# A change to a kernel

A Trainium2 kernel in raw Bass. Each change is traced through the code before it is run; then its result is given, and at the end why.

## The inputs

From the reference program:

~~~python
D_MODEL = 1024
BATCH = 1
SEQ = 256
DEPTH = 1
GRID_W = 64
CTX_LEN = 256
NA_HEAD_DIM = 64
N_NA_HEADS = (D_MODEL // 2) // NA_HEAD_DIM
NA_WIDTH = N_NA_HEADS * NA_HEAD_DIM
NA_WIN_H = 8
NA_WIN_W = 16
NA_QBLOCK_W = 16
NA_KSPAN_W = NA_QBLOCK_W + NA_WIN_W
ROPE_BASE = 10000.0
HG_DK = 128
HG_DV = 128
N_HG_HEADS = (D_MODEL // 2) // HG_DV
HG_KEY_WIDTH = N_HG_HEADS * HG_DK
HG_WIDTH = N_HG_HEADS * HG_DV
HG_CHUNK = 32
MIX_WIDTH = NA_WIDTH + HG_WIDTH
IN_COLS = 3 * NA_WIDTH + 3 * HG_KEY_WIDTH + 2 * HG_WIDTH
N_EXPERTS = 16
EC_CAPACITY_FACTOR = 2
D_EXPERT = ((8 * D_MODEL // 3 + 63) // 64) * 64
RMS_EPS = 1e-6
DEPTH_2 = 2
EPS = 1e-6
A_HEADS = 4
A_HEAD_DIM = 128
A_WIDTH = A_HEADS * A_HEAD_DIM
SHORT_CONV_W = 5
DELTA_CHUNK = 64
B_Q_HEADS = 8
B_KV_HEADS = 2
B_HEAD_DIM = 64
B_GROUP = B_Q_HEADS // B_KV_HEADS
B_WIDTH = B_Q_HEADS * B_HEAD_DIM
B_KV_WIDTH = B_KV_HEADS * B_HEAD_DIM
ROPE_AXIS_PAIRS = B_HEAD_DIM // 4
ROPE_THETA = 10000.0
Q_BLOCK = 128
def setup_inputs(seed=0):
    out = dict(first_inputs(seed))
    for name, value in second_inputs(seed + 1).items():
        if name != "x":
            out[name + "_2"] = value
    return out
def setup_inputs(seed=0):
    import zlib
    import numpy as np
    out = dict(_drawn_inputs(seed))
    spreads = {}
    factors = {'g_post2': 3.549,
     'na_rpb': 2.743,
     'g_mix_post_2': 3.069,
     'g_ffn_post_2': 3.176,
     'hyb_out_norm_2': 3.691,
     'hyb_q_norm_2': 8.0,
     'hyb_k_norm_2': 8.0,
     'conf_b_in_2': 8.0,
     'conf_dw_b_2': 6.138,
     'conf_ln_g_2': 3.679,
     'conf_ln_b_2': 22.199,
     'conf_b_out_2': 6.683}
    for name, (base, spread) in spreads.items():
        noise = np.random.default_rng([zlib.crc32(name.encode()), seed]).standard_normal(out[name].shape)
        drawn = base * np.exp(spread * noise) if base else spread * noise
        out[name] = jnp.asarray(drawn.astype(out[name].dtype))
    for name, factor in factors.items():
        out[name] = (out[name] * factor).astype(out[name].dtype)
    return out
~~~

## The kernel

This version passes the check below. Parts that the changes do not touch are left out, as marked.

~~~python
import numpy as np
import concourse.bass as bass
from concourse import mybir
from contextlib import ExitStack
LAST_STAGE = 99
F32 = mybir.dt.float32
U32 = mybir.dt.uint32
ALU = mybir.AluOpType
ACT = mybir.ActivationFunctionType
AX = mybir.AxisListType
P = 128
D = 1024
KT = D // P
SEQ = 256
TT = SEQ // P
HALF = 512
# ... lines 17 to 33 left out
N_LEVELS = 6
# ... lines 35 to 37 left out
def constants():
# ... lines 39 to 54 left out
    for k in range(N_LEVELS):
        w = 1 << k
        m = (a // (2 * w) == b // (2 * w)) & (a // w % 2 == 1) & (b // w % 2 == 0)
        parts[f"level{k}_0"] = m
        parts[f"level{k}_1"] = m.T
    tok = np.arange(SEQ)
    freq = (10000.0 ** (-np.arange(16, dtype=np.float32) / 16)).astype(np.float32)
    rows = (tok // 64).astype(np.float32)[:, None] * freq
    cols = (tok % 64).astype(np.float32)[:, None] * freq
    cos = np.concatenate([np.cos(rows)] * 2 + [np.cos(cols)] * 2, 1)
    sin = np.concatenate([-np.sin(rows), np.sin(rows), -np.sin(cols), np.sin(cols)], 1)
# ... lines 66 to 72 left out
    at, places = 0, {}
# ... lines 74 to 84 left out
    at, places = 0, {}
# ... lines 86 to 90 left out
ROW_AT, N_ROWS = places_of(ROWS)
def program(nc, T, out):
    ctx = ExitStack()
    with ctx:
# ... lines 95 to 101 left out
        rows = sb("rows", N_ROWS)
# ... lines 103 to 107 left out
        A = sb("arena", 23552)
# ... lines 109 to 118 left out
        def const(name):
            at, n = CONST_AT[name]
            return consts[:, at:at + n]
# ... lines 122 to 124 left out
        def row(name):
            at, n = ROW_AT[name]
            return rows[:, at:at + n]
        def R(at, n):
            return A[:, at:at + n]
# ... lines 130 to 144 left out
        class Line:
            def __init__(self, eng, own):
                self.eng, self.own, self.n, self.given, self.had = eng, S(own), 0, {}, {}
            def run(self, ins):
                ins.then_inc(self.own, 1)
                self.n += 1
                self.eng.wait_ge(self.own, self.n)
            def give(self, ins, tag):
                ins.then_inc(S(tag), 1)
                self.given[tag] = self.given.get(tag, 0) + 1
                self.eng.wait_ge(S(tag), self.given[tag])
            def need(self, tag, times=1, by=1):
                self.had[tag] = self.had.get(tag, 0) + times
                self.eng.wait_ge(S(tag), self.had[tag] * by)
            def need_load(self, tag, times=1):
                self.need(tag, times, 16)
            def take(self, tag):
                b, n = place[tag]
                self.eng.wait_ge(bank_filled[b], n + 1)
                return psum[:, b, :]
            def filled(self, tag):
                b, n = place[tag]
                self.eng.wait_ge(bank_filled[b], n + 1)
            def ready(self, tag):
                b, n = place[tag]
                self.eng.wait_ge(bank_drained[b], n + 1)
            def drain(self, ins, tag):
                b, n = place[tag]
                ins.then_inc(bank_drained[b], 1)
                self.eng.wait_ge(bank_drained[b], n + 1)
# ... lines 175 to 185 left out
        QL, KL, VL, ZG, QB, BKV = 4096, 5120, 7168, 9216, 10240, 11264
# ... lines 187 to 191 left out
        DL, DT_, DTT, DN, DC = E0, E0 + 1024, E0 + 2048, E0 + 3072, E0 + 4096
        VBG, KBG, UU, WW = E0 + 5120, E0 + 6144, E0 + 7168, E0 + 8192
        KTL, QDD, INT = E0 + 9216, E0 + 10240, E0 + 11264
# ... lines 195 to 200 left out
        def G_STATE(d):
            return R(TMPD if d == 0 else VL + 1024, HALF)
        DELTA_PASSES = [(1, 0), (1, 1), (0, 0), (0, 1)]
        def sm(at, n):
            return small[:, at:at + n]
        @block.tensor
        def _(pe):
# ... lines 208 to 220 left out
            def mm(o, lhsT, rhs, start, stop, done=None, signal=None, frees=None):
# ... lines 222 to 227 left out
                elif signal is not None:
                    m.then_inc(S(signal), 1)
                elif frees is not None:
# ... lines 231 to 233 left out
            def transpose(o, i, done=None):
                m = nc.tensor.transpose(o, i, const("ident")[0:i.shape[0], 0:i.shape[0]])
# ... lines 236 to 245 left out
            def modulation(tag, cname):
# ... lines 247 to 259 left out
                if tag == "mod1":
                    line.need_load("consts_loaded")
                for j in range(4):
                    b = fill((tag, "cols", j))
                    for m in range(12):
                        mm(b[:, 2 * m:2 * m + 2], R(MR + m * P, P)[32 * j:32 * j + 2, :],
                           const("ident")[32 * j:32 * j + 2, 32 * j:32 * j + 2], start=True, stop=True,
                           done=(tag, "cols", j) if m == 11 else None)
                for g in range(2):
                    for h in range(2):
                        j, off = divmod(2 * D + g * 3 * D + h * HALF, MODQ)
                        b = fill((tag, "gate", g, h))
                        mm(b, const("first")[32 * j:32 * j + 2, :], R(MR + off, HALF)[32 * j:32 * j + 2, :],
# ... lines 273 to 345 left out
            modulation("mod1", "c1")
# ... lines 347 to 398 left out
            for d in range(2):
                for t in range(TT):
                    b = fill(("hgc", d, t))
                    whole = (1 - t if d == 0 else t)
                    mm(b, const("after" if d == 0 else "before"), ZC(d, t), True, not whole,
                       done=None if whole else ("hgc", d, t))
                    if whole:
                        mm(b, const("ones"), ZC(d, 1 - t), False, True, done=("hgc", d, t))
            b = fill("decay")
            for d in range(2):
                for t in range(TT):
                    for h in range(HG_HEADS):
                        at = ((d * 2 + t) * 4 + h) * 4
                        mm(b[:, at:at + 4], ZL(d, t)[:, h * P:(h + 1) * P], const("chunk32"), True, True,
# ... lines 413 to 421 left out
            for d in range(2):
                for t in range(TT):
                    for kind in ("pre32", "suf32"):
                        b = fill(("hg", kind, d, t))
                        mm(b, const(f"{kind}_{d}"), ZL(d, t), True, True, done=("hg", kind, d, t))
# ... lines 427 to 495 left out
            for e in range(0, N_EXPERTS, 2):
                b = fill(("posb", e))
                for i in range(2):
                    mm(b[:, i * 256:(i + 1) * 256], const("ident")[0:16, e + i:e + i + 1].to_broadcast([16, P]),
# ... lines 500 to 615 left out
            b = fill("gsums")
            b1 = fill("gsums1")
            for t in range(4):
                for d in range(2):
                    at = t * 8 + d * 4
                    g = sm(64 + at, 4)
                    mm(b[:, at:at + 4], const(f"pre64_{d}"), g, True, True)
                    mm(b[:, 32 + at:36 + at], const(f"suf64_{d}"), g, True, True)
            for n in range(2):
                for t in range(4):
                    o = (b[:, 64 + t * 8:72 + t * 8], b1[:, t * 8:t * 8 + 8])[n]
                    mm(o, const("ones")[64 * n:64 * n + 64, :], sm(64 + t * 8, 8)[64 * n:64 * n + 64, :],
                       True, True, done=("gsums", "gsums1")[n] if t == 3 else None)
            line.need("qk_l2")
            for seg, d in DELTA_PASSES:
                lat = seg == 0
                if d == 0:
                    for t in range(TT):
                        tt = seg * 2 + t
                        transpose4(("kT", seg, t), [R(KL + tt * HALF + h * P, P) for h in range(4)])
                        if lat:
                            transpose4(("qTd", t), [R(QL + t * HALF + h * P, P) for h in range(4)])
                    for t in range(TT):
                        line.ready(("kT", seg, t))
                        if lat:
                            line.ready(("qTd", t))
                for t in range(TT):
                    line.need("gtri")
                    b = fill(("dec", seg, d, t))
                    for h in range(4):
                        mm(b[:, h * P:(h + 1) * P], R(DN + t * HALF + h * P, P), const(f"suf64_{d}"), True, True,
                           done=("dec", seg, d, t) if h == 3 else None)
                    b = fill(("gram", seg, d, t))
                    for h in range(4):
                        kt = R(KTT + t * HALF + h * P, P)
                        mm(b[:, h * P:(h + 1) * P], kt, kt, True, True, done=("gram", seg, d, t) if h == 3 else None)
                if lat:
                    for t in range(TT):
                        line.need("gtri2")
                        b = fill(("decT", d, t))
                        for h in range(4):
                            mm(b[:, h * P:(h + 1) * P], R(DC + t * HALF + h * P, P), const(f"pre64_{d}"), True, True,
                               done=("decT", d, t) if h == 3 else None)
                        b = fill(("kq", d, t))
                        for h in range(4):
                            mm(b[:, h * P:(h + 1) * P], R(KTT + t * HALF + h * P, P), R(QTT + t * HALF + h * P, P),
                               True, True, done=("kq", d, t) if h == 3 else None)
                        line.need("qd_ready")
                        transpose4(("qdT", d, t), [R(DTT + t * HALF + h * P, P) for h in range(4)])
                for lv in range(N_LEVELS):
                    for t in range(TT):
                        line.need("c_ready")
                        b = fill(("n1", seg, d, lv, t))
                        for h in range(4):
                            rhs = const("ident") if lv == 0 else R(DTT + t * HALF + h * P, P)
                            mm(b[:, h * P:(h + 1) * P], R(DC + t * HALF + h * P, P), rhs, True, True,
                               done=("n1", seg, d, lv, t) if h == 3 else None)
                    if lv == 0:
                        continue
                    for t in range(TT):
                        line.ready(("n1", seg, d, lv, t))
                        if lv < N_LEVELS - 1:
                            b = fill(("tct", seg, d, lv, t))
                            for h in range(4):
                                mm(b[:, h * P:(h + 1) * P], R(DN + t * HALF + h * P, P), R(DT_ + t * HALF + h * P, P),
                                   True, True, done=("tct", seg, d, lv, t) if h == 3 else None)
                        b = fill(("tctT", seg, d, lv, t))
# ... lines 683 to 688 stand in the diff
                    b = fill(("u", seg, d, t))
                    for h in range(4):
                        mm(b[:, h * P:(h + 1) * P], R(DTT + t * HALF + h * P, P), R(VBG + t * HALF + h * P, P),
                           True, True, done=("u", seg, d, t) if h == 3 else None)
                    b = fill(("w", seg, d, t))
                    for h in range(4):
                        mm(b[:, h * P:(h + 1) * P], R(KBG + t * HALF + h * P, P), R(DTT + t * HALF + h * P, P),
                           True, True, done=("w", seg, d, t) if h == 3 else None)
                for t in range(TT):
                    line.ready(("u", seg, d, t))
                    line.ready(("w", seg, d, t))
                    if lat:
                        line.ready(("qdT", d, t))
                for i in range(4):
                    t, n = divmod(i if d == 0 else 3 - i, 2)
                    r = slice(64 * n, 64 * n + 64)
                    st = R(SST + i % 2 * HALF, HALF)
                    if i == 0:
                        line.need("d_state")
                    else:
                        line.ready(("dkv", seg, d, i - 1))
                    b = fill(("ws", seg, d, i))
                    for h in range(4):
                        mm(b[r, h * P:(h + 1) * P], R(WW + t * HALF + h * P + 64 * n, 64), st[:, h * P:(h + 1) * P],
                           True, True, done=("ws", seg, d, i) if h == 3 else None)
                    if lat:
                        if d == 0 and n == 0:
                            fill(("dlo", t), bank=6 + t)
                        o = psum[:, 6 + t, :]
                        for h in range(4):
                            mm(o[r, h * P:(h + 1) * P], R(QDD + t * HALF + h * P + 64 * n, 64),
                               st[:, h * P:(h + 1) * P], d == 0 and h == 0, False)
                    line.ready(("ws", seg, d, i))
                    b = fill(("dkv", seg, d, i))
                    for h in range(4):
                        mm(b[:, h * P:(h + 1) * P], R(KTL + t * HALF + h * P, P)[r, :],
                           R(VNW + h * P, P)[r, :], True, True, done=("dkv", seg, d, i) if h == 3 else None)
# ... lines 726 to 754 left out
            for name, at, ready in (("mean", CV, "conf_mean_in"), ("var", SQ, "conf_var_in")):
                line.need(ready)
                b = fill(("conf", name))
                for k in range(KT):
                    mm(b[:, 0:256], const("ones"), R(at + k * 256, 256), start=(k == 0), stop=(k == 7),
# ... lines 760 to 775 left out
        def _(v):
            line = Line(v, "dve_own")
            run, give, need, take, drain = line.run, line.give, line.need, line.take, line.drain
            def bc(a, shape):
                return a.to_broadcast(shape)
# ... lines 781 to 839 left out
            def rope(a, c, s, n_heads, tmp):
# ... lines 841 to 843 left out
                for r in range(2):
                    run(v.tensor_tensor(tv[:, :, :, r, :], av[:, :, :, 1 - r, :],
                                        bc(sv[:, :, r, :].unsqueeze(1), [P, n_heads, 2, 16]), ALU.mult))
                a3 = a.rearrange("p (h e) -> p h e", h=n_heads)
                run(v.tensor_tensor(a3, a3, bc(c.unsqueeze(1), [P, n_heads, HEAD]), ALU.mult))
                return v.tensor_tensor(a, a, tmp, ALU.add)
            def attention(tag, bias, o_tag, outs):
                n = TT * 8
                for i in range(n + 2):
# ... lines 853 to 858 left out
                    if i >= 2:
                        j = i - 2
                        ps = take((tag, "pT", j))
                        if j >= 2:
# ... lines 863 to 865 left out
                            else:
                                line.filled((o_tag, jt))
                        drain(v.tensor_copy(R((WT if bias else WT2) + j % 2 * HALF, HALF), ps), (tag, "pT", j))
                        if j % 8 == 7:
# ... lines 870 to 872 left out
                            drain(v.tensor_tensor(outs[jt].rearrange("p (h e) -> p h e", h=8),
                                                  ps.rearrange("p (h e) -> p h e", h=8),
                                                  bc(sm(616 + jt * 8, 8).unsqueeze(2), [P, 8, HEAD]), ALU.mult),
# ... lines 876 to 887 left out
            line.need_load("rows_loaded")
            line.need_load("mb_loaded", 2)
            modulation("mod1", "g_pre1", "g_pre2", True)
# ... lines 891 to 895 left out
            line.filled(("x1", 1, 1))
# ... lines 897 to 906 left out
            for t in range(TT):
                line.filled(("qT", t))
            for which in range(2):
                for t in range(TT):
                    a = R(PL + which * D + t * HALF, HALF)
                    ins = rope(a, const(f"cos{t}"), const(f"sin{t}"), NA_HEADS, R(WP, HALF))
# ... lines 913 to 954 left out
            for d in range(2):
                for t in range(TT):
# ... lines 957 to 959 left out
                    mask = bc(const(f"pre32_{d}").bitcast(U32).unsqueeze(1), [P, 4, P])
                    drain(v.copy_predicated(am, mask, take(tag).rearrange("p (h c) -> p h c", h=4)), tag)
            line.ready("decay")
            for i in range(7):
                for d in range(2):
# ... lines 965 to 969 left out
                    run(v.tensor_tensor(new.rearrange("p (h e) -> p h e", h=4), old.rearrange("p (h e) -> p h e", h=4),
                                        bc(dec, [P, 4, P]), ALU.mult))
                    drain(v.tensor_tensor(new, new, take(("hgkv", i, d)), ALU.add), ("hgkv", i, d))
            def readout(o_tag, squares, gain, gate_tag, gate, outs):
# ... lines 974 to 977 left out
                for t in range(TT):
                    o3 = outs[t].rearrange("p (h e) -> p h e", h=4)
                    tag = (o_tag, t)
                    drain(v.tensor_tensor(o3, take(tag).rearrange("p (h e) -> p h e", h=4),
                                          bc(sm(724 + 4 * t, 4).unsqueeze(2), [P, 4, P]), ALU.mult), tag)
                    run(v.tensor_tensor(o3, o3, bc(gain.unsqueeze(1), [P, 4, P]), ALU.mult))
# ... lines 984 to 994 left out
                    drain(v.tensor_copy(dst, ps.rearrange("p (k n) -> p k n", k=4)), (tag, "T", t, 0))
# ... lines 996 to 1030 left out
            for t in range(TT):
                give(v.tensor_tensor(R(SEL + t * HALF, HALF).rearrange("p (e s) -> p e s", e=16),
                                     bc(const("iota").unsqueeze(1), [P, 16, CAP]),
                                     bc(sm(48 + t * 16, 16).unsqueeze(2), [P, 16, CAP]), ALU.is_equal), "sel")
            for e in range(0, N_EXPERTS, 2):
                drain(v.tensor_scalar(R(SALL + e * 256, 512), take(("posb", e)), const("slot"), None, ALU.is_equal),
# ... lines 1037 to 1073 left out
            line.filled(("x3", 1, 1))
# ... lines 1075 to 1077 left out
            line.filled(("ctx2", 1, 1))
# ... lines 1079 to 1082 left out
            for ff in range(12):
# ... lines 1084 to 1087 left out
                if ff >= 2:
                    line.filled(("qkvT", ff - 2))
# ... lines 1090 to 1117 left out
            for t in range(TT):
                q = R(QB + t * HALF, HALF)
                q3 = q.rearrange("p (h e) -> p h e", h=8)
                run(v.tensor_tensor(q3, q3, bc(sm(576 + 8 * t, 8).unsqueeze(2), [P, 8, HEAD]), ALU.mult))
                run(v.tensor_tensor(q3, q3, bc(row("q_norm").unsqueeze(1), [P, 8, HEAD]), ALU.mult))
                run(rope(q, const(f"cos{t}"), const(f"sin{t}"), 8, tmp))
                give(v.tensor_scalar(q, q, HEAD ** -0.5, None, ALU.mult), "qb_ready")
            for t in range(4):
                k = R(BKV + t * 272 + 16, P)
                k3 = k.rearrange("p (h e) -> p h e", h=2)
                run(v.tensor_tensor(k3, k3, bc(sm(592 + 2 * t, 2).unsqueeze(2), [P, 2, HEAD]), ALU.mult))
                run(v.tensor_tensor(k3, k3, bc(row("k_norm").unsqueeze(1), [P, 2, HEAD]), ALU.mult))
                if t < 2:
                    run(rope(k, const(f"cos{t}"), const(f"sin{t}"), 2, tmp[:, 0:P]))
                dup = R(KDUP + t * 256, 256).rearrange("p (h r e) -> p h r e", h=2, r=2)
                give(v.tensor_copy(dup, bc(k3.unsqueeze(2), [P, 2, 2, HEAD])), "kb_ready")
# ... lines 1134 to 1136 left out
                return sm(at, 32).rearrange("p (t n) -> p t n", t=4)
            run(v.tensor_tensor(s4(64), x8, bc(row("dt_bias").unsqueeze(1), [P, 4, 8]), ALU.add))
            run(v.tensor_scalar(s4(96), s4(64), -1.0, None, ALU.mult))
            run(v.tensor_tensor(s4(96), s4(96), s4(64), ALU.min))
            give(v.tensor_scalar(s4(64), s4(64), 0.0, None, ALU.max), "soft_in")
            need("soft_exp")
            give(v.tensor_scalar(sm(96, 32), sm(96, 32), 1.0, None, ALU.add), "soft_one")
            need("soft_ln")
            run(v.tensor_tensor(sm(64, 32), sm(64, 32), sm(96, 32), ALU.add))
            run(v.tensor_tensor(s4(64), s4(64), bc(sm(160, 8).unsqueeze(1), [P, 4, 8]), ALU.mult))
            give(v.tensor_scalar(sm(64, 32), sm(64, 32), -1.0, None, ALU.mult), "gb_ready")
            attention("gq", False, "gqo", [R(QB + t * HALF, HALF) for t in range(TT)])
            if LAST_STAGE < 11:
                return
            groups = [R(QL + t * HALF, HALF) for t in range(2)] + [R(KL + t * HALF, HALF) for t in range(4)]
            for i, a in enumerate(groups):
                run(v.tensor_tensor(R(TMPD, HALF), a, a, ALU.mult))
                heads_ss(R(TMPD, HALF), 4, P, 716 + 4 * i)
            rms_scale(24, 1.0, 716, 576)
            run(v.tensor_scalar(sm(576, 8), sm(576, 8), P ** -0.5, None, ALU.mult))
            for i, a in enumerate(groups):
                a3 = a.rearrange("p (h e) -> p h e", h=4)
                ins = v.tensor_tensor(a3, a3, bc(sm(576 + 4 * i, 4).unsqueeze(2), [P, 4, P]), ALU.mult)
                if i < 5:
                    run(ins)
                else:
                    give(ins, "qk_l2")
            line.ready("gsums1")
            for seg, d in DELTA_PASSES:
                lat = seg == 0
                if d == 0:
                    for t in range(TT):
                        drain(v.tensor_copy(R(KTT + t * HALF, HALF), take(("kT", seg, t))), ("kT", seg, t))
                        if lat:
                            drain(v.tensor_copy(R(QTT + t * HALF, HALF), take(("qTd", t))), ("qTd", t))
                def per_head(vec):
                    return bc(vec.unsqueeze(2), [P, 4, P])
                def h3(at):
# ... lines 1175 to 1195 stand in the diff
                    for t in range(TT):
                        at = t * 8 + d * 4
                        give(v.tensor_tensor(h3(DC + t * HALF), bc(const(f"suf64_{d}").unsqueeze(1), [P, 4, P]),
                                             per_head(sm(64 + at, 4)), ALU.mult), "gtri2")
                        line.ready(("decT", d, t))
                        tag = ("kq", d, t)
                        run(v.tensor_tensor(h3(INT + t * HALF), h3(INT + t * HALF),
                                            bc(const(f"pre64_{d}").unsqueeze(1), [P, 4, P]), ALU.mult))
                        drain(v.tensor_tensor(R(INT + t * HALF, HALF), R(INT + t * HALF, HALF), take(tag), ALU.mult), tag)
                        give(v.tensor_tensor(h3(DTT + t * HALF), h3(QL + t * HALF), per_head(sm(256 + at, 4)), ALU.mult),
                             "qd_ready")
                        tag = ("qdT", d, t)
# ... lines 1208 to 1225 stand in the diff
                        ps = take(tb)
                        if lv < N_LEVELS - 1:
                            drain(v.tensor_tensor(R(DT_ + t * HALF, HALF), R(DT_ + t * HALF, HALF), take(ta),
                                                  ALU.subtract), ta)
# ... lines 1230 to 1236 stand in the diff
                    give(v.tensor_copy(R(SST, HALF), G_STATE(d)), "d_state")
                for i in range(4):
                    t, n = divmod(i if d == 0 else 3 - i, 2)
                    r = slice(64 * n, 64 * n + 64)
                    old, new = R(SST + i % 2 * HALF, HALF), R(SST + (1 - i % 2) * HALF, HALF)
                    if lat and i >= 1:
                        if (d, i) == (1, 2):
                            line.filled(("dlo", 1))
                        else:
                            need("o_added")
                    tag = ("ws", seg, d, i)
                    drain(v.tensor_tensor(R(VNW, HALF)[r, :], R(UU + t * HALF, HALF)[r, :], take(tag)[r, :],
                                          ALU.subtract), tag)
                    el = sm(320 + n * 32 + (seg * 2 + t) * 8 + d * 4, 4)
                    run(v.tensor_tensor(new.rearrange("p (h e) -> p h e", h=4), old.rearrange("p (h e) -> p h e", h=4),
                                        per_head(el), ALU.mult))
                    tag = ("dkv", seg, d, i)
                    dst = G_STATE(d) if seg == 1 and i == 3 else new
                    drain(v.tensor_tensor(dst, new, take(tag), ALU.add), tag)
                if lat and d == 0:
                    need("o_added")
            readout("dlo", [R(DL + t * HALF, HALF) for t in range(TT)], row("out_norm"), "z_gate",
                    [R(ZG + t * HALF, HALF) for t in range(TT)],
                    [R(E0 + 1024 + t * HALF, HALF) for t in range(TT)])
            if LAST_STAGE < 12:
                return
            mix_T("out2")
            post(fetch_rows(lambda t, c: ("out2", c, t), YF), YF, ZTF, 0)
            normalise(X, YF)
            modulated_T("f0", 8, 24, 0, XT, 256, 0)
            ffn(0)
            post(fetch_rows(lambda t, c: ("ffd0", t, c), YF), YF, ZTF, 1)
            if LAST_STAGE < 13:
                return
            give(v.memset(R(MB, MODQ), 0.0), "mb_zeroed")
            line.need_load("mb_loaded", 2)
            modulation("mod2_1", "g_mix1", "g_ffn1", False)
# ... lines 1274 to 1309 left out
            give(v.tensor_tensor(cv3, cv3, bc(mu.unsqueeze(1), [P, KT, 256]), ALU.subtract), "centred")
# ... lines 1311 to 1313 left out
            give(v.tensor_tensor(cv3, cv3, bc(r_.unsqueeze(1), [P, KT, 256]), ALU.mult), "ln_in")
# ... lines 1315 to 1321 left out
        def _(a):
# ... lines 1323 to 1345 left out
            def attention(tag, wp):
                for i in range(16):
                    need("row_max")
                    ps = take((tag, i))
                    if i >= 2:
                        line.filled((tag, "pT", i - 2))
# ... lines 1352 to 1359 left out
            def mix_T(tag):
                for t in range(TT):
                    ps = take((tag, "T", t, 1))
                    dst = R(XT + 1024, 1024).rearrange("p (k n) -> p k n", k=4)[:, :, t * P:(t + 1) * P]
                    drain(a.copy(dst, ps.rearrange("p (k n) -> p k n", k=4)), (tag, "T", t, 1))
# ... lines 1365 to 1369 left out
            line.need_load("rows_loaded")
# ... lines 1371 to 1377 left out
            for i, c in enumerate((1, 2, 4, 5, 6)):
                for t in range(2, 4):
                    tag = ("in1", c, t)
                    drain(a.copy(R(PC + i * D + (t - 2) * HALF, HALF), take(tag)), tag)
            if LAST_STAGE < 3:
                return
            for t in range(TT):
                for tag, which in ((("qT", t), 0), (("kcT", t), 1)):
                    dst = R(XT + which * 1024, 1024).rearrange("p (i n) -> p i n", i=4)[:, :, t * P:(t + 1) * P]
                    drain(a.copy(dst, take(tag).rearrange("p (i n) -> p i n", i=4)), tag)
            for t in range(TT):
                for tag, which in ((("qrT", t), 2), (("krT", t), 3)):
                    dst = R(XT + which * 1024, 1024).rearrange("p (i n) -> p i n", i=4)[:, :, t * P:(t + 1) * P]
                    drain(a.copy(dst, take(tag).rearrange("p (i n) -> p i n", i=4)), tag)
# ... lines 1392 to 1424 left out
            for d in range(2):
                for t in range(TT):
                    for which, at in ((0, QDT), (1, KDT)):
                        tag = ("hgT", which, d, t)
                        drain(a.copy(R(at + (2 * d + t) * HALF, HALF), take(tag)), tag)
# ... lines 1430 to 1447 left out
            for e in range(N_EXPERTS):
# ... lines 1449 to 1453 left out
                if e:
                    line.filled(("comb", e - 1, 1, 1))
                for half in range(2):
                    tag = ("y", e, half)
                    drain(a.copy(R(YS + half * HALF, HALF), take(tag)), tag)
# ... lines 1459 to 1469 left out
            for ff in range(13):
                if ff < 12:
# ... lines 1472 to 1474 left out
                    drain(a.copy(dst, take(tag).rearrange("p (s n) -> p s n", s=2)[:, 0:n, :]), tag)
                if ff >= 1:
                    f = ff - 1
                    need("conv_sum")
                    co = R(COUT + f % 2 * HALF, SEQ if f < 4 else HALF)
                    give(a.activation(co, co, ACT.Silu), "conv_done")
                    tag = ("qkvT", f)
                    ps = take(tag)
                    kind, h = divmod(f, 4)
                    base, tiles = ((QL, 2), (KL, 4), (VL, 4))[kind]
                    dst = R(base, tiles * HALF).rearrange("p (t n) -> p t n", t=tiles)[:, :, h * P:(h + 1) * P]
                    drain(a.copy(dst, ps.rearrange("p (t n) -> p t n", t=4)[:, 0:tiles, :]), tag)
            if LAST_STAGE < 10:
                return
            root(sm(576, 24))
            for t in range(TT):
                dst = R(QBT, 1024).rearrange("p (i n) -> p i n", i=4)[:, :, t * P:(t + 1) * P]
                drain(a.copy(dst, take(("qbT", t)).rearrange("p (i n) -> p i n", i=4)), ("qbT", t))
            for g in range(2):
                drain(a.copy(R(KBT + g * HALF, HALF), take(("kbT", g))), ("kbT", g))
            need("soft_in")
            run(a.activation(sm(160, 8), row("a_log"), ACT.Exp))
            give(a.activation(sm(96, 32), sm(96, 32), ACT.Exp), "soft_exp")
            need("soft_one")
            give(a.activation(sm(96, 32), sm(96, 32), ACT.Ln), "soft_ln")
            attention("gq", WP2)
            if LAST_STAGE < 11:
                return
            ba = R(BKV, 4 * 272).rearrange("p (t n) -> p t n", t=4)
            run(a.activation(sm(224, 32).rearrange("p (t n) -> p t n", t=4), ba[:, :, 0:8], ACT.Sigmoid))
            for t in range(TT):
                z = R(ZG + t * HALF, HALF)
                give(a.activation(z, z, ACT.Silu), "z_gate")
            root(sm(576, 24))
            drain(a.activation(sm(256, 96), take("gsums")[:, 0:96], ACT.Exp), "gsums")
            drain(a.activation(sm(352, 32), take("gsums1")[:, 0:32], ACT.Exp), "gsums1")
            for seg, d in DELTA_PASSES:
                for t in range(TT):
                    tag = ("dec", seg, d, t)
                    drain(a.activation(R(DL + t * HALF, HALF), take(tag), ACT.Exp), tag)
                if seg == 0:
# ... lines 1516 to 1521 stand in the diff
            mix_T("out2")
            sum_rows(lambda t: R(YF + t * D, D), JKF, lambda t, c: ("out2", c, t))
            need("x_ready", 2)
            sum_rows(lambda t: X[:, t, :], JKF)
            modulated_T("f0", 8, 24, 0, XT, 256, 0)
            ffn(0)
            sum_rows(lambda t: R(YF + t * D, D), JKF, lambda t, c: ("ffd0", t, c))
            if LAST_STAGE < 13:
                return
            need("x_ready", 2)
            sum_rows(lambda t: X[:, t, :], JKF)
            need("mod_cols")
            modulated_T("x4", 0, 0, 0, XT, 256, 0)
            for f in range(KT // 2):
                if f >= 2:
                    line.ready(("conf", f - 2, 0))
                tag = ("conf", f, 1)
                ps = take(tag)
                for i in range(2):
                    ins = a.activation(R(SGF + f % 2 * 512 + i * 256, 256), ps[:, i * 256:(i + 1) * 256], ACT.Sigmoid,
                                       bias=col("conf_b_in")[:, KT + 2 * f + i:KT + 2 * f + i + 1])
                    if i == 0:
                        run(ins)
                    else:
                        drain(ins, tag)
            need("centred")
            give(a.activation(R(SQ, 2048), R(CV, 2048), ACT.Square), "conf_var_in")
            line.ready(("conf", "var"))
            give(a.activation(R(MU + 256, 256), R(MU + 256, 256), ACT.Sqrt), "root_ready")
            need("ln_in")
            for f in range(KT):
                c = R(CV + f * 256, 256)
                give(a.activation(c, c, ACT.Silu, scale=col("ln_g")[:, f:f + 1], bias=col("ln_b")[:, f:f + 1]), "conf_u")
            sum_rows(lambda t: R(YF + t * D, D), JKF, lambda t, c: ("confo", c, t))
            need("x_ready", 2)
            sum_rows(lambda t: X[:, t, :], JKF)
            modulated_T("f1", 8, 24, 0, XT, 256, 0)
            ffn(1)
            sum_rows(lambda t: R(YF + t * D, D), JKF, lambda t, c: ("ffd1", t, c))
        @block.gpsimd
        def _(g):
            line = Line(g, "pool_own")
            if LAST_STAGE < 3:
                return
            line.need_load("bias_loaded")
            b3 = R(BIAS, 4096).rearrange("p (a k) -> p a k", k=64)
            line.give(g.tensor_tensor(b3, b3, const("window").unsqueeze(1).to_broadcast([P, 64, 64]), ALU.add), "bias_ready")
            if LAST_STAGE < 4:
                return
            for i in range(4):
# ... lines 1572 to 1577 stand in the diff
            def load(dst, src, tag):
                s.dma_start(dst, src).then_inc(S(tag), 16)
            by_order = list(order)
            def weights_in(key, *parts):
                n = order[key]
                if n >= RING:
                    freed, times = freed_by[by_order[n - RING]]
                    s.wait_ge(freed, times)
                for src, view in parts:
                    s.dma_start(view(slot(n % RING)), src).then_inc(slot_loaded[n % RING], 16)
            def mod_in(tag, w, k0, k1):
                for k in range(k0, k1):
                    for h in range(2):
                        src = w[k * P:(k + 1) * P, :].rearrange("p (j h n) -> p j h n", j=4, h=2)[:, :, h, :]
                        weights_in((tag, k, h), (src, lambda s: s.rearrange("p (j n) -> p j n", j=4)))
            def proj_in(tag, w, at, n, key):
                for h in range(2):
                    src = w[h * 512:(h + 1) * 512, at:at + n].rearrange("(k p) n -> p k n", p=P)
                    weights_in((tag, key, h), (src, lambda s: s[:, 0:4 * n].rearrange("p (k n) -> p k n", k=4)))
            def pair_in(tag, w, second, pairs):
                for f in range(pairs):
                    for h in range(2):
                        parts = []
                        for u in range(2):
                            src = w[h * 512:(h + 1) * 512, u * second + f * 256:u * second + (f + 1) * 256]
                            parts.append((src.rearrange("(k p) n -> p k n", p=P),
                                          lambda s, u=u: s[:, 0:2048].rearrange("p (k u n) -> p k u n", k=4, u=2)[:, :, u, :]))
                        weights_in((tag, f, h), *parts)
            def down_in(tag, w):
                for i in range((FT + 2) // 3):
                    n = min(3, FT - 3 * i)
                    src = w[i * 384:i * 384 + n * P, :].rearrange("(k p) n -> p k n", p=P)
                    weights_in((tag, i), (src, lambda s, n=n: s[:, 0:n * D].rearrange("p (k n) -> p k n", k=n)))
            def biases(b):
                line.need("mb_zeroed")
                for i in range(2):
                    load(R(MB, MODQ)[i:P:32, :], b.rearrange("(j n) -> j n", j=4), "mb_loaded")
            def post_rows(a, b):
                load(R(PR, D), a.partition_broadcast(P), "post_rows")
                load(R(PR2, D), b.partition_broadcast(P), "post_rows")
# ... lines 1618 to 1631 stand in the diff
            if LAST_STAGE >= 3:
                line.ready(("mod1", "gate", 1, 1))
                rows_in(R(BIAS, 4096), T["bias"], "bias_loaded")
            if LAST_STAGE >= 2:
                for c in range(3, 8):
                    proj_in("in1", T["w_in"], c * 512, 512, c)
            if LAST_STAGE >= 5:
                for c in range(2):
                    proj_in("out1", T["w_out"], c * 512, 512, c)
            for e in range(N_EXPERTS if LAST_STAGE >= 7 else 0):
                for k in range(KT):
                    for u, name in enumerate(("w_gate", "w_up")):
                        weights_in(("expert", e, u, k), (T[name][e, k * P:(k + 1) * P, :], lambda s: s[:, 0:D_EXPERT]))
                for half in range(2):
                    for j in range(4):
                        blk = T["w_down"][e, j * COLG:(j + 1) * COLG, half * HALF:(half + 1) * HALF]
                        weights_in(("down", e, half, j),
                                   (blk[0:QMAIN * P, :].rearrange("(p q) n -> p q n", q=QMAIN),
                                    lambda s: s.rearrange("p (q n) -> p q n", q=6)[:, 0:QMAIN, :]),
                                   (blk[QMAIN * P:COLG, :],
                                    lambda s: s[0:TAIL].rearrange("p (q n) -> p q n", q=6)[:, QMAIN, :]))
            if LAST_STAGE >= 9:
                mod_in("mod2_0", T["w_mod_2"][0], 0, 2)
                biases(T["b_mod_2"][0])
                line.need("x_ready", 4)
                post_rows(T["g_mix_post"][0], T["g_ffn_post"][0])
                rows_in(R(CX, 2048), T["ctx_2"], "ctx_loaded")
                mod_in("mod2_0", T["w_mod_2"][0], 2, KT)
                for i in range(4):
                    weights_in(("qkv", i), (T["hyb_w"][:, i * 384:(i + 1) * 384].rearrange("(k p) n -> p k n", p=P),
                                            lambda s: s.rearrange("p (k n) -> p k n", k=KT)))
                proj_in("hyb", T["hyb_w"], 1536, 512, "z")
                proj_in("hyb", T["hyb_w"], 2064, 512, "q")
                weights_in(("hyb", "bkv"),
                           (T["hyb_w"][:, 2048:2064].rearrange("(k p) n -> p k n", p=P),
                            lambda s: s[:, 0:2176].rearrange("p (k n) -> p k n", k=KT)[:, :, 0:16]),
                           (T["hyb_w"][:, 2576:2832].rearrange("(k p) n -> p k n", p=P),
                            lambda s: s[:, 0:2176].rearrange("p (k n) -> p k n", k=KT)[:, :, 16:272]))
# ... lines 1670 to 1674 left out
            if LAST_STAGE >= 13:
                mod_in("mod2_1", T["w_mod_2"][1], 0, 2)
                biases(T["b_mod_2"][1])
                post_rows(T["g_mix_post"][1], T["g_ffn_post"][1])
                load(R(E0 + 4096, D), T["conf_b_out"].partition_broadcast(P), "bout_loaded")
                mod_in("mod2_1", T["w_mod_2"][1], 2, KT)
# ... lines 1681 to 1698 left out
    T = {name: nc.dram_tensor(name + "_dram", a.shape, mybir.dt.from_np(a.dtype), kind="ExternalInput").ap()
         for name, a in arrays.items()}
# ... lines 1701 to 1704 left out
def layout(i):
# ... lines 1706 to 1729 left out
    return {
        "cols": np.concatenate([parts[n] for n, _ in COLS], 1),
        "rows": np.concatenate([row_parts[n] for n, _ in ROWS]),
# ... lines 1733 to 1735 left out
        "w_mod": i["w_mod"][0], "b_mod": i["b_mod"][0], "g_post1": i["g_post1"][0], "g_post2": i["g_post2"][0],
# ... lines 1737 to 1743 left out
~~~

## The check

Each version is built for the chip and then run in the instruction-level simulator with its race detector on. The run must end, and the outputs must be finite and agree with the reference within bounds. A version can fail by a data race, a semaphore race, a deadlock, NaN or inf, wrong values, a read of memory that it has not written, or a refusal by the build. The simulator fills memory that was never written with NaN and refuses most reads of bytes that still belong to an earlier tile. The race detector takes semaphore waits and drains, with what follows from them, as order. Queue order serves between TensorE's matmuls and transposes, except in the row-tile case below; on another engine it does not order a compute instruction's write after an earlier compute instruction's read, whatever the distance. It also counts as data races, when nothing orders them, two engines on one PSUM bank and 32-partition quadrant, reads included; two matmuls from different row tiles of one tiling mode into one bank and quadrant; and two Pool instructions in which different Q7 cores both read or both write the same 16 partitions, the cores being counted from each operand's start partition. A wait on an engine's compute instruction covers its earlier compute instructions. Most reads of SBUF or PSUM bytes last written under another tensor's name are refused, padding included.

## Change 1, to the kernel above

~~~diff
--- before.py
+++ after.py
@@ -683,6 +683,7 @@
                         for h in range(4):
                             mm(b[:, h * P:(h + 1) * P], R(DT_ + t * HALF + h * P, P), R(DN + t * HALF + h * P, P),
                                True, True, done=("tctT", seg, d, lv, t) if h == 3 else None)
+                line.need("kv_scaled", TT)
                 for t in range(TT):
                     line.ready(("tctT", seg, d, N_LEVELS - 1, t))
                 for t in range(TT):
@@ -1175,21 +1176,13 @@
                     return R(at, HALF).rearrange("p (h e) -> p h e", h=4)
                 for t in range(TT):
                     at = (seg * 2 + t) * 8 + d * 4
-                    g, beta = sm(64 + at, 4), sm(224 + at, 4)
-                    eg, es = sm(256 + at, 4), sm(288 + at, 4)
-                    k3, v3 = h3(KL + (seg * 2 + t) * HALF), h3(VL + (seg * 2 + t) * HALF)
+                    g = sm(64 + at, 4)
                     give(v.tensor_tensor(h3(DN + t * HALF), bc(const(f"pre64_{d}").unsqueeze(1), [P, 4, P]),
                                          per_head(g), ALU.mult), "gtri")
-                    run(v.tensor_tensor(h3(VBG + t * HALF), v3, per_head(beta), ALU.mult))
-                    run(v.tensor_tensor(h3(KBG + t * HALF), k3, per_head(beta), ALU.mult))
-                    run(v.tensor_tensor(h3(KBG + t * HALF), h3(KBG + t * HALF), per_head(eg), ALU.mult))
-                    run(v.tensor_tensor(h3(KTL + t * HALF), k3, per_head(es), ALU.mult))
                 for t in range(TT):
                     at = (seg * 2 + t) * 8 + d * 4
                     line.ready(("dec", seg, d, t))
                     tag = ("gram", seg, d, t)
-                    run(v.tensor_tensor(h3(DL + t * HALF), h3(DL + t * HALF),
-                                        bc(const(f"suf64_{d}").unsqueeze(1), [P, 4, P]), ALU.mult))
                     run(v.tensor_tensor(h3(DL + t * HALF), h3(DL + t * HALF), per_head(sm(224 + at, 4)), ALU.mult))
                     drain(v.tensor_tensor(R(DL + t * HALF, HALF), R(DL + t * HALF, HALF), take(tag), ALU.mult), tag)
                 if lat:
@@ -1208,18 +1201,12 @@
                         drain(v.tensor_copy(R(QDD + t * HALF, HALF), take(tag)), tag)
                 ident4 = bc(const("ident").unsqueeze(1), [P, 4, P])
                 for lv in range(N_LEVELS):
-                    for t in range(TT):
-                        give(v.tensor_tensor(h3(DC + t * HALF), h3(DL + t * HALF),
-                                             bc(const(f"level{lv}_{d}").unsqueeze(1), [P, 4, P]), ALU.mult), "c_ready")
-                    for t in range(TT):
-                        tag = ("n1", seg, d, lv, t)
-                        n1 = take(tag).rearrange("p (h e) -> p h e", h=4)
-                        if lv == 0:
+                    if lv == 0:
+                        for t in range(TT):
+                            tag = ("n1", seg, d, lv, t)
+                            n1 = take(tag).rearrange("p (h e) -> p h e", h=4)
                             run(v.tensor_tensor(h3(DT_ + t * HALF), ident4, h3(DC + t * HALF), ALU.subtract))
                             drain(v.tensor_tensor(h3(DTT + t * HALF), ident4, n1, ALU.subtract), tag)
-                        else:
-                            drain(v.tensor_copy(h3(DN + t * HALF), n1), tag)
-                    if lv == 0:
                         continue
                     for t in range(TT):
                         ta, tb = ("tct", seg, d, lv, t), ("tctT", seg, d, lv, t)
@@ -1230,7 +1217,6 @@
                         drain(v.tensor_tensor(R(DTT + t * HALF, HALF), R(DTT + t * HALF, HALF), ps, ALU.subtract), tb)
                 for t in range(TT):
                     drain(v.tensor_copy(R(UU + t * HALF, HALF), take(("u", seg, d, t))), ("u", seg, d, t))
-                    drain(v.tensor_copy(R(WW + t * HALF, HALF), take(("w", seg, d, t))), ("w", seg, d, t))
                 if seg == 1:
                     give(v.memset(R(SST, HALF), 0.0), "d_state")
                 else:
@@ -1516,6 +1502,13 @@
                     for t in range(TT):
                         tag = ("decT", d, t)
                         drain(a.activation(R(INT + t * HALF, HALF), take(tag), ACT.Exp), tag)
+                for lv in range(1, N_LEVELS):
+                    for t in range(TT):
+                        tag = ("n1", seg, d, lv, t)
+                        drain(a.copy(R(DN + t * HALF, HALF), take(tag)), tag)
+                for t in range(TT):
+                    tag = ("w", seg, d, t)
+                    drain(a.copy(R(WW + t * HALF, HALF), take(tag)), tag)
             squares("dlo", DL)
             if LAST_STAGE < 12:
                 return
@@ -1572,6 +1565,37 @@
                 if i == 0:
                     line.filled("decay")
                 line.give(g.memset(R(PC + 2 * D + i * HALF, HALF), 0.0), "am_zeroed")
+            if LAST_STAGE < 11:
+                return
+            def h3(at):
+                return R(at, HALF).rearrange("p (h e) -> p h e", h=4)
+            def per_head(at):
+                return sm(at, 4).unsqueeze(2).to_broadcast([P, 4, P])
+            for seg, d in DELTA_PASSES:
+                for lv in range(N_LEVELS):
+                    for t in range(TT):
+                        if lv == 0:
+                            line.ready(("gram", seg, d, t))
+                            if seg == 0:
+                                line.filled(("decT", d, t))
+                        else:
+                            line.filled(("n1", seg, d, lv - 1, t))
+                            if lv == 1:
+                                line.ready(("n1", seg, d, 0, t))
+                        mask = const(f"level{lv}_{d}").unsqueeze(1).to_broadcast([P, 4, P])
+                        line.give(g.tensor_tensor(h3(DC + t * HALF), h3(DL + t * HALF), mask, ALU.mult), "c_ready")
+                    for t in range(TT):
+                        at = (seg * 2 + t) * 8 + d * 4
+                        k3, v3 = h3(KL + (seg * 2 + t) * HALF), h3(VL + (seg * 2 + t) * HALF)
+                        if lv == 1:
+                            line.ready("gsums")
+                            line.run(g.tensor_tensor(h3(VBG + t * HALF), v3, per_head(224 + at), ALU.mult))
+                        elif lv == 2:
+                            line.run(g.tensor_tensor(h3(KBG + t * HALF), k3, per_head(224 + at), ALU.mult))
+                        elif lv == 3:
+                            line.run(g.tensor_tensor(h3(KBG + t * HALF), h3(KBG + t * HALF), per_head(256 + at), ALU.mult))
+                        elif lv == 4:
+                            line.give(g.tensor_tensor(h3(KTL + t * HALF), k3, per_head(288 + at), ALU.mult), "kv_scaled")
         @block.sync
         def _(s):
             line = Line(s, "sp_own")
@@ -1618,14 +1642,17 @@
             def rows_in(dst, src, tag):
                 load(dst.rearrange("p (t n) -> p t n", t=TT), src.rearrange("(t p) n -> p t n", p=P), tag)
             load(cols[:, :], T["cols"], "cols_loaded")
-            mod_in("mod1", T["w_mod"], 0, 3)
+            mod_in("mod1", T["w_mod"], 0, 4)
             load(consts[:, :], T["consts"], "consts_loaded")
             biases(T["b_mod"])
+            mod_in("mod1", T["w_mod"], 4, 5)
             rows_in(x[:, :], T["x"], "x_loaded")
+            load(rows[:, :], T["rows"].partition_broadcast(P), "rows_loaded")
+            mod_in("mod1", T["w_mod"], 5, 6)
             rows_in(R(CX, 2048), T["ctx"], "ctx_loaded")
+            mod_in("mod1", T["w_mod"], 6, 7)
             post_rows(T["g_post1"], T["g_post2"])
-            load(rows[:, :], T["rows"].partition_broadcast(P), "rows_loaded")
-            mod_in("mod1", T["w_mod"], 3, KT)
+            mod_in("mod1", T["w_mod"], 7, KT)
             if LAST_STAGE >= 2:
                 for c in range(3):
                     proj_in("in1", T["w_in"], c * 512, 512, c)
~~~

### Trace

1. Hunks in order.
- PE: adds `line.need("kv_scaled", TT)` before the last tctT waits.
- DVE, pass head: drops the VBG, KBG and KTL products and the `suf64` mask on DL.
- DVE, levels: drops the DC writes with their `c_ready` gives, and the DN copies of `n1` for lv >= 1. Keeps the DT_ and DTT work.
- DVE: drops the WW copy.
- ACT: adds DN copies of `n1` for lv 1..5 and the WW copies.
- Pool: adds the DC writes with `c_ready`, plus VBG, KBG and KTL with `kv_scaled`.
- SP: moves loads among the `mod1` weight loads.

2. Counts. Per pass PE needs `c_ready` 6*2 = 12 times and Pool gives 12, so 48 over four passes. `kv_scaled` is given at lv 4 for t = 0, 1, which is 2 per pass against `need(..., TT)` = 2, total 8. DVE no longer gives `c_ready`, so each semaphore has a single incrementing engine. Counts agree.

3. Does dropping the `suf64` mask change values? DL now feeds only `h3(DL) * level{lv}_{d}` on Pool. The level masks need a and b in the same 2w block and in opposite halves; for w = 1..32 they make up the strict triangle of each 64 block and are zero elsewhere. The exponent is a sum of mask products with g, and g ends with a multiplication of a nonnegative softplus by the exp of `a_log` and by -1.0, so g <= 0 and exp stays at most 1. Entries outside the mask are finite and become zero. The exact `suf64` definition is left out, but the triangle it serves contains these levels. No fault seen.

4. DC at lv 0. Pool waits `ready(("gram", seg, d, t))`, which DVE increments on its last DL product. In seg 0 it also waits `filled(("decT", d, t))`, after PE has read the gtri2 DC. The previous pass's `n1` reads of DC precede this pass's gram on PE, and matmuls complete in program order. DVE reads DC for DT_ after `take(tag)` of n1 lv 0, whose matmul followed `need("c_ready")`. Closed.

5. DC at lv 1: Pool waits filled and ready of n1 lv 0; DVE's `run` on DT_ finished before that drain. At lv 2..5 PE's n1 is the only DC reader, and `filled(("n1", seg, d, lv - 1, t))` covers it. DL's next overwrite by ACT follows the next dec matmul, which PE issues after `c_ready` of lv 5. Closed.

6. DN. ACT copies n1(lv, t) into DN after the fill. Earlier readers, dec or the lv-1 tct and tctT matmuls, come before n1(lv, t) on PE. PE reads DN only after `line.ready(("n1", seg, d, lv, t))`. DVE's next-pass gtri write follows its take of the lv 5 tctT. Closed.

7. The removed block also carried an order. Formerly DVE gave `c_ready` for level lv+1 only after finishing level lv's DT_ and DTT updates, because `drain` waits for its own increment. Who orders PE's read of DTT at level lv+1 now?
PE in n1: `rhs = const("ident") if lv == 0 else R(DTT + t * HALF + h * P, P)`.
DVE writes: `drain(v.tensor_tensor(R(DTT + t * HALF, HALF), R(DTT + t * HALF, HALF), ps, ALU.subtract), tb)`, tb = tctT(lv, t).

8. First trip, lv 1, t 0. Pool waits `line.ready(("n1", seg, d, 0, t))`, incremented by DVE's initial DTT write. Pool then gives `c_ready`, so PE reads an initialised DTT. Ordered.

9. Second trip, lv 2, t 0. Pool waits only `filled(("n1", seg, d, 1, 0))`, a PE event that precedes tctT(1, 0). It writes DC and gives `c_ready`. The intervening Pool VBG products depend on `ready("gsums")` and on Pool itself, not on this pass's DVE work. PE, after issuing tct and tctT of lv 1, passes `need("c_ready")` and issues n1(2, 0), reading DTT. DVE must still take tctT(1, 0), take tct(1, 0), subtract into DT_, then subtract into DTT. No printed wait in the PE loop names tctT(1, 0): the only `ready` there is n1 of the level just issued, now incremented by ACT, and tctT is waited only for `N_LEVELS - 1` after all levels.

10. Could the bank wait in `fill` supply the order by reuse? Lines 209 to 220 and the place of tags are left out, so the ring size is not printed. The sequence at lv 1 is n1 t0, n1 t1, tct t0, tctT t0, tct t1, tctT t1, then n1(2, t0). tctT(1, 0) is three fills earlier and tctT(1, 1) is one fill before n1(2, t0) and two before n1(2, t1). In PSUM of eight banks, with `bank=6 + t` set aside for dlo, a rotation of six makes n1(2, t0) reuse n1(1, t0)'s bank, drained by ACT. A rotation of eight reuses n1(0, t0)'s. Neither waits for the DTT update. Only reuse at distance three for t0 would help, which eight banks with u, w, dec and gram in flight hardly suggest.

11. Middle trip, lv 3 or 4, t 1: tctT(lv-1, 1) was filled two fills before n1(lv, 1), and Pool's condition is again n1(lv-1, 1) filled. Same hole. Last trip, lv 5: same, n1(5, t) reads DTT that DVE writes at lv 4. Up to lv 4 DT_ may be saved at distance six, since tct(lv, t) would reuse tct(lv-1, t)'s bank and that drain is the DT_ write. With eight it would not be.

12. Does ACT add a hidden edge? ACT's copies wait `bank_filled` of n1 and their own drains only; it never waits for DVE in these levels. None found.

13. VBG, KBG and KTL: written at lv 1..4 after this pass's n1 fills, hence after the last pass's u, w and dkv reads on PE. PE reads them after `kv_scaled`; `run` on Pool orders the two KBG writes, which start at one partition and so use the same cores. `G_STATE(1)` at VL + 1024 is the seg 1, t 0 value tile; DVE writes it at the end of pass (1, 1), after PE's `kv_scaled`. Closed. Pool touches no PSUM, as the Trainium skill's PSUM page requires; its operands are SBUF.

14. WW: ACT drains w after u and w fill in PE order, and PE waits `ready(("w", ...))` before ws. ACT and DVE drain different tags in PE's fill order, so no cycle appears. bank_drained stays serialised by one holder at a time.

15. SP: `mod1` keys stay in order 0..4, 4..5, 5..6, 6..7, 7..8, and PE needs `consts_loaded` only after its k loop, by the printed guard. `biases` waits on DVE's memset. The loads keep their destinations and counts. No fault seen.

16. Weighing. Counts, DC, DN, KV and WW close. The DTT edge from DVE to PE at levels 2..5 was carried by DVE's `c_ready` and is gone. The race detector would find the SBUF write of DTT and the matmul read unordered in the first pass at lv 2. Stale values might follow, but the unordered access is met first. The reservation is the unprinted body of `fill`. The forecast is a data race.

Verdict before the run: it fails with a data race (chance of passing: 6 in 100).

### Result

The version failed with a data race.

~~~text
RaceCondition: Single-core race (core 0)
WRITE(arena) without proper synchronization with prior op READ(arena) which is PE instruction #4587, but this WRITE is only synchronized with PE instructions through #4578.
Prior Instruction I-5830 :  PE Matmult wait:S[bank4_drained]>=75 out=[dt.float32@psum_set+2048:[[4096, 128], [1, 128]]] in=[dt.float32@arena_set+13312:[[23552, 128], [1, 128]], dt.float32@arena_set+15360:[[23552, 128], [1, 128]]] start_tensor_calc=True stop_tensor_calc=True tile_size=(128, 128) tile_position=(0, 0) 
Current Instruction I-10371 : DVE TensorTensor wait:S[bank0_drained]>=76 out=[dt.float32@arena_set+13312:[[23552, 128], [1, 512]]] in=[dt.float32@arena_set+13312:[[23552, 128], [1, 512]], dt.float32@psum_set+512:[[4096, 128], [1, 512]]] op=AluOpType.subtract  update:S[bank1_drained]++1
~~~

## Trying a fix

Step 9 names it: PE #4587 is n1 at t 0, reading DTT (13312) and DC (15360) into bank 4. DVE's DTT subtract takes the preceding level's tctT from bank 1, ending at #4578; eight matmuls of tct and tctT at t 1 lie between.

~~~diff
--- before.py
+++ after.py
@@ -666,4 +666,6 @@
                     for t in range(TT):
                         line.need("c_ready")
+                        if lv >= 2:
+                            line.ready(("tctT", seg, d, lv - 1, t))
                         b = fill(("n1", seg, d, lv, t))
                         for h in range(4):
~~~

From level 2 on, PE reads DTT only after DVE has drained tctT of the level before. DVE writes DT_ earlier in the same trip, so tct and tctT are covered too. Level 1 keeps Pool's wait on n1 of level 0. DVE's drain needs only matmuls already issued, so no cycle arises, and no count changes. A pass is expected; the risk is a second fault in the moved Pool or ACT work, or in left-out lines. Chance of passing: 89 in 100.

The patched version passed the check.

The passing run confirms that the added waits order PE's `DTT` reads after DVE's updates, and it shows no second fault in the version as a whole; the patched version was not run on a chip. It cures the fault. Pool may still form `DC` ahead of DVE; PE's `n1` gives up running ahead, which the original order did not allow either. The same wait in Pool before it gives `c_ready` would also order the reads, but Pool could then no longer form `DC` ahead of DVE.

## Why change 1 failed

The deciding rule is in the check and the Trainium skill's architecture page: engines run in parallel, and only semaphores order them. Before the change DVE gave `c_ready` itself, after the `drain` of its `DTT` update, so one wait covered both `DC` and `DTT`. Pool's `c_ready` vouches only for `DC` from level 2 on. A chip could multiply by a stale `DTT` and give wrong values (not run).

The trace in hindsight. Steps 7 to 9 decided it: they found the order that DVE's `c_ready` had carried and the level at which it first goes missing.

Step 10 is false in "Only reuse at distance three for t0 would help": reuse at distance one or two would wait on `tctT` or `tct` of t 1, which DVE drains after the t 0 update, so it would order too.

The message settles the doubt over `fill`: `tctT` t 0 is in bank 1 and the next `n1` in bank 4, three fills on, and the bank 4 wait does not supply the order. Steps 3, 10, 11 and 15 leaned on left-out lines. No second fault was named, and the patched version supports the closings of the other steps in the simulator.

To carry over. When a semaphore's give moves from one engine to another, list every read and write that the old engine had finished before that give and that work after the wait relies on, and check that some wait still orders each, here the writes of `DTT` and `DT_`.
